# A change to a kernel

A Trainium2 kernel in raw Bass. Each change is traced through the code before it is run; then its result is given, and at the end why.

## The inputs

From the reference program:

~~~python
D_MODEL = 1024
BATCH = 1
SEQ = 512
DEPTH = 1
N_MIXERS = 3
EPS = 1e-6
ATTN_GROUPS = ((128, 1), (512, 4), (2048, 16))
ATTN_N_GROUPS = len(ATTN_GROUPS)
ATTN_HEADS_PER_GROUP = 8
ATTN_HEAD_DIM = 64
ATTN_BLOCK = 128
ATTN_GROUP_WIDTH = ATTN_HEADS_PER_GROUP * ATTN_HEAD_DIM
ATTN_IN_WIDTH = ATTN_N_GROUPS * 3 * ATTN_GROUP_WIDTH
CONV_CHANNELS = D_MODEL
CONV_WIDTH = 31
HGRN_EXPAND = 128
HGRN_HEADS = D_MODEL // HGRN_EXPAND
HGRN_KEY_DIM = HGRN_HEADS * HGRN_EXPAND
HGRN_HEAD_V = D_MODEL // HGRN_HEADS
HGRN_VALUE_DIM = HGRN_HEADS * HGRN_HEAD_V
HGRN_CHUNK = 64
FFN_HIDDEN = 2816
FFN_CONV_WIDTH = 3
N_ATTN_LAYERS = len(range(0, DEPTH, N_MIXERS))
N_CONV_LAYERS = len(range(1, DEPTH, N_MIXERS))
N_HGRN_LAYERS = len(range(2, DEPTH, N_MIXERS))
MEM_LEN = 256
BLOCK = 128
WINDOW = 128
DA_HEADS = 8
DA_HEAD_DIM = 64
DA_V_DIM = 2 * DA_HEAD_DIM
WA_HEADS = 16
WA_KV_HEADS = 4
WA_HEAD_DIM = 64
XA_HEADS = 4
XA_HEAD_DIM = 256
N_BRANCH = 3
IN_W = sum(IN_WIDTHS)
def setup_inputs(seed=0):
    out = dict(first_inputs(seed))
    for name, value in second_inputs(seed + 1).items():
        if name != "x":
            out[name + "_2"] = value
    return out
def setup_inputs(seed=0):
    import zlib
    import numpy as np
    out = dict(_drawn_inputs(seed))
    spreads = {}
    factors = {'mixer_norm': 5.975,
     'ffn_norm': 2.765,
     'attn_q_gain': 8.0,
     'attn_k_gain': 8.0,
     'mem_norm_g_2': 8.0,
     'da_lambda_q1_2': 2.908,
     'da_subln_g_2': 21.504,
     'wa_sink_2': 64.0,
     'ffn_conv_b': 5.329,
     'da_lambda_k2_2': 5.722,
     'w_wa_o_2': 5.561,
     'ffn_norm_g_2': 8.0,
     'w_router_2': 2.784,
     'w_exp_gate_2': 2.791}
    for name, (base, spread) in spreads.items():
        noise = np.random.default_rng([zlib.crc32(name.encode()), seed]).standard_normal(out[name].shape)
        drawn = base * np.exp(spread * noise) if base else spread * noise
        out[name] = __import__('jax').numpy.asarray(drawn.astype(out[name].dtype))
    for name, factor in factors.items():
        out[name] = (out[name] * factor).astype(out[name].dtype)
    return out
~~~

## The kernel

This version passes the check below. Parts that the changes do not touch are left out, as marked.

~~~python
import concourse.bass as bass
from concourse import mybir
from contextlib import ExitStack
S, D, P = 512, 1024, 128
TT, KT = S // P, D // P
EPS = 1e-6
NEG = -1e30
GROUPS, HEADS1, DH = 3, 8, 64
GW = HEADS1 * DH
FH, FB = 2816, 2816 // P
MEM = 256
DA_H, WA_H, WA_KV, XA_H, NB = 8, 16, 4, 4, 3
NE, CAP, FE = 16, 64, 2048
PAIRS, FT = NE // 2, FE // P
NS, SLOT = 8, 2048
ES = 9
ARENA = 31232
RS = 4
HALF = SLOT // 2
# ... lines 20 to 27 left out
NORM_TILES = [TT, MEM // P, TT, TT, TT]
# ... lines 29 to 34 left out
def build(nc, I, out):
# ... lines 36 to 38 left out
    with ctx:
# ... lines 40 to 45 left out
        ring, ring_at = place(sb("ring", [P, NS, SLOT]), NS * SLOT)
# ... lines 47 to 73 left out
        def ar(off, *shape):
            n = 1
            for s in shape:
                n *= s
            v = arena[:, off:off + n]
            if len(shape) == 2:
                v = v.rearrange("p (a b) -> p a b", a=shape[0])
            elif len(shape) == 3:
                v = v.rearrange("p (a b c) -> p a b c", a=shape[0], b=shape[1])
            return v
        def part(name, base, off, *shape):
            return nc.alloc_sbuf_tensor_at(name, [P, *shape], f32r, offset=base + 4 * off)[:]
        w_hi = part("w_hi", ring_at, RS * SLOT, 2, HALF)
        w_lo = part("w_lo", ring_at, RS * SLOT + 2 * HALF, 2, HALF)
        h_hi = part("h_hi", hT_at, 0, KT, S)
        h_lo = part("h_lo", ring_at, RS * SLOT + 4 * HALF, KT, S)
        oT_hi = part("oT_hi", arena_at, 0, 4, S)
        oT_lo = part("oT_lo", arena_at, 2048, 4, S)
        act_hi = part("act_hi", arena_at, 0, FB, S)
        act_lo = part("act_lo", arena_at, 13312, FB, S)
        mem_hi = part("mem_hi", arena_at, 25856, KT, MEM)
        mem_lo = part("mem_lo", arena_at, 27904, KT, MEM)
        br_hi = part("br_hi", arena_at, 4096, KT, S)
        br_lo = part("br_lo", arena_at, 8192, KT, S)
        mg_hi = part("mg_hi", arena_at, 0, KT, S)
        mg_lo = part("mg_lo", arena_at, 27136, KT, S)
        coef_pair = part("coef_pair", arena_at, 23040, S)
        sel_wide = part("sel_wide", arena_at, 23552, GROUPS * HEADS1, 64)
        root_pair = part("root_pair", arena_at, 11264, S)
# ... lines 103 to 150 left out
        xeT = ar(8192, KT, P)
        act_e = [ar(9216, FT, CAP), ar(25600, FT, CAP)]
        Y = ar(10240, D)
        act_tok = ar(11264, FE // 2)
        sg_e = ar(12288, FE)
        OH = ar(14336, TT, P)
        OHg = ar(14848, TT, P)
        ohst = ar(15360, S)
        fing = ar(15872, D)
        iota1 = ar(16896, CAP)
        aff = ar(16960, TT, NE)
        lg = ar(17024, TT, NE)
        slotT = ar(17088, TT, NE)
        small = ar(17152, 16)
        top = ar(17168, CAP)[0:NE]
        junk4 = ohst
        affT = ar(25600, S)[0:NE]
        wk = ar(26112, S)[0:NE]
        ge = ar(13312, 2, TT, NE)
        at_slot = ar(13440, 2, TT, NE)
        half_ssq = ar(13568, 2, TT)
        parts_T = ar(13600, S)
        tri = ar(26624, P)
        ones = ar(26752, P)
        pick = ar(26880, NE)
        hflat = hT[:].rearrange("p k n -> p (k n)")
        eslot = ([ring[:, 6:8, :].rearrange("p s n -> p (s n)"), ar(4096, 2 * SLOT), ar(17408, 2 * SLOT), ar(21504, 2 * SLOT)]
# ... lines 178 to 184 stand in the diff
            return ONCE[n] if n in ONCE else eslot[slot_use(n) % ES]
        def chunk_landed(n):
            if n in ONCE:
                return once_landed[n], 32
            slot, before = slot_use(n) % ES, slot_use(n) // ES
            more = sum(slot_use(m) % ES == slot and m <= n for m in HALVED)
            return elanded[slot], 16 * (before + 1 + more)
        def slot_user_before(n):
            return next(m for m in range(n) if m not in ONCE and slot_use(m) == slot_use(n) - ES)
        mk_kept = nc.dram_tensor("mk_kept", (P, KT, MEM), f32, kind="Internal").ap()
        mv_kept = nc.dram_tensor("mv_kept", (P, 2, D), f32, kind="Internal").ap()
        def pair_view(v):
            return v.rearrange("p t (a c) -> p t a c", a=2)
        landed = [sem(f"landed{i}") for i in range(RS)]
# ... lines 199 to 205 stand in the diff
        consts, masks_done, m2i_ready, m2_ready = sem("consts"), sem("masks_done"), sem("m2i_ready"), sem("m2_ready")
        vec_ps, vec_done = sem("vec_ps"), sem("vec_done")
        n_sq, n_rt, n_xn, n_tp, n_evA, n_evD = (sem(n) for n in ("n_sq", "n_rt", "n_xn", "n_tp", "n_evA", "n_evD"))
        qk_ps, qr_done, sq_done, ssq_ps, rt_done, rr_done, qk_done = (sem(n) for n in ("qk_ps", "qr_done", "sq_done", "ssq_ps", "rt_done", "rr_done", "qk_done"))
        v_ps, v_ev = sem("v_ps"), sem("v_ev")
        mk_ps, mk_ev = sem("mk_ps"), sem("mk_ev")
        s_ps, sm_done, nm_done, p_done, t_ps, pt_done, pv_done, o_ev = (sem(n) for n in ("s_ps", "sm_done", "nm_done", "p_done", "t_ps", "pt_done", "pv_done", "o_ev"))
        r_ps, rowd, rowexp, coef_done, bc_ps, bc_done = (sem(n) for n in ("r_ps", "rowd", "rowexp", "coef_done", "bc_ps", "bc_done"))
        oT_done, oT_high, oT_low = sem("oT_done"), sem("oT_high"), sem("oT_low")
        wo_ps, x1_done = sem("wo_ps"), sem("x1_done")
        f_ps, f_id, conv_done, silu_done, act_done = (sem(n) for n in ("f_ps", "f_id", "conv_done", "silu_done", "act_done"))
        dn_ps, x2_done = sem("dn_ps"), sem("x2_done")
        pj_ps, pjA, pjD = sem("pj_ps"), sem("pjA"), sem("pjD")
        al_done, wal_done = sem("al_done"), sem("wal_done")
        sd_ps, sd_done, dnm_done, de_done, a_done, dt_ps, dpt_done, dpv, dO_ev = (sem(n) for n in ("sd_ps", "sd_done", "dnm_done", "de_done", "a_done", "dt_ps", "dpt_done", "dpv", "dO_ev"))
        lam_sum, lam_exp = sem("lam_sum"), sem("lam_exp")
        on_sq, on_ps, on_rt, on_rr, on_done = (sem(n) for n in ("on_sq", "on_ps", "on_rt", "on_rr", "on_done"))
        sw_ps, sw_done, wnm_done, we_done, aw_done, wt_ps, wpt_done, wpv, wO_ev = (sem(n) for n in ("sw_ps", "sw_done", "wnm_done", "we_done", "aw_done", "wt_ps", "wpt_done", "wpv", "wO_ev"))
        sx_ps, xnm_done, xe1_done, ax_done, xt_ps, xpt_done, xpv, xO_ev = (sem(n) for n in ("sx_ps", "xnm_done", "xe1_done", "ax_done", "xt_ps", "xpt_done", "xpv", "xO_ev"))
        g_ps, g_raw, gsig, m_done, br_high, br_low = (sem(n) for n in ("gate_ps", "gate_raw", "gate_sig", "m_done", "br_high", "br_low"))
        wo2_ps, x3_done = sem("wo2_ps"), sem("x3_done")
        rt_ps, lg_done, lexp, affd, affT_ps, least_d, least_ps = (sem(n) for n in ("rt_ps", "lg_done", "lexp", "affd", "affT_ps", "least_d", "least_ps"))
        half_done, ge_done, cum_ps = sem("half_done"), sem("ge_done"), sem("cum_ps")
        parts_ev, lg_ps = sem("parts_ev"), sem("lg_ps")
        oh_done, ohg_done, og_ps, st_done = (sem(n) for n in ("oh_done", "ohg_done", "og_ps", "st_done"))
        ga_ps, xe_done, sg_done, am_done, tr_done, yA_done, yD_done = (sem(n) for n in ("ga_ps", "xe_done", "sg_done", "am_done", "tr_done", "yA_done", "yD_done"))
        c_ps, cb_done = sem("c_ps"), sem("cb_done")
# ... lines 233 to 250 left out
        def fill_ended(fill, u, part):
            job = fill[u][part] if u >= 0 else ()
# ... lines 253 to 273 left out
        def split_cols(srcs, done, value):
            for i, src in enumerate(srcs):
                for half in range(2):
                    halves.append((len(chunks), cols_half(half), done, value + 2 * i + half + 1))
                chunks.append(src)
        def split_rows(srcs, done, value):
            for i, src in enumerate(srcs):
# ... lines 281 to 283 left out
                chunks.append(src)
        w1, wi, wm = I["attn_w_in"][0], I["w_in_2"][0], I["w_mem_kv_2"][0]
# ... lines 286 to 294 left out
        for half in range(2):
            split_rows(tok_chunks(I["attn_w_out"][0], half * 512, 512, GW // P), wo_ps, 4 * (half + 1))
        stage["ffn"] = len(halves)
        for jj in range(FB // 2):
# ... lines 299 to 301 left out
            for c in (0, FH):
                chunks += col_chunks(I["ffn_w_up"][0], c + 256 * jj, 256)
        split_rows([rows_k(I["ffn_w_down"][0], f, 2, 0, D) for f in range(0, FB, 2)], dn_ps, 8)
# ... lines 305 to 315 left out
        wb = [I["w_da_o_2"][0], I["w_wa_o_2"][0], I["w_xa_o_2"][0]]
# ... lines 317 to 320 left out
        for half in range(2):
            split_rows(tok_chunks(I["w_out_2"][0], 512 * half, 512), wo2_ps, 4 * (half + 1))
# ... lines 323 to 326 left out
        wg_e, wu_e, wd_e = (I[n][0] for n in ("w_exp_gate_2", "w_exp_up_2", "w_exp_down_2"))
# ... lines 328 to 336 left out
        def fills(g):
            if g + 1 < GROUPS:
                todo = [("v", 2 * m + i, part) for m in range(2) for part in range(2) for i in range(2)]
# ... lines 340 to 350 left out
        nbase = [sum(NORM_TILES[:k]) for k in range(6)]
# ... lines 352 to 364 left out
        def _(sp):
            def load_vectors():
                for i, n in enumerate(("mixer_norm", "ffn_norm", "attn_norm_g_2", "mem_norm_g_2", "ffn_norm_g_2")):
                    sp.dma_start(vrow[8 * i:8 * i + 8, 0, :],
                                 I[n][0].rearrange("(k p) -> k p", p=P)).then_inc(in_vec, 16)
                sp.dma_start(vrow[CB:CB + 44, 0, :], I["ffn_conv_b"][0].rearrange("(k p) -> k p", p=P)).then_inc(in_vec, 16)
                sp.dma_start(vrow[0:88, 1, :], I["ffn_conv_w"][0, 0:2].rearrange("a (k p) -> (a k) p", p=P)).then_inc(in_vec, 16)
                sp.dma_start(vrow[0:44, 2, :], I["ffn_conv_w"][0, 2].rearrange("(k p) -> k p", p=P)).then_inc(in_vec, 16)
                for half in range(2):
                    c = slice(64 * half, 64 * half + 64)
                    sp.dma_start(vrow[0:3, 3, c], I["attn_q_gain"][0]).then_inc(in_vec, 16)
                    sp.dma_start(vrow[3:6, 3, c], I["attn_k_gain"][0]).then_inc(in_vec, 16)
                sp.dma_start(vrow[6:7, 3, :], I["da_subln_g_2"]).then_inc(in_vec, 16)
            def load_rest():
                sp.dma_start(memt, I["mem_2"][0].rearrange("(t p) d -> p t d", p=P)).then_inc(in_mem, 16)
                sp.dma_start(wr[:, :, 0:NE], I["w_router_2"][0].rearrange("(k p) e -> p k e", p=P)).then_inc(in_small, 16)
                sp.dma_start(sink[:], I["wa_sink_2"].partition_broadcast(P).rearrange("p a h -> p (a h)")).then_inc(in_small, 16)
            for t in range(TT):
                sp.dma_start(x[:, t, :], I["x"][0, t * P:(t + 1) * P, :]).then_inc(in_x[t], 16)
            for c, src in enumerate(chunks):
                if c == 1:
                    load_vectors()
                if c == RS:
                    load_rest()
                if c >= RS:
                    sp.wait_ge(w_split, split_end[c - RS])
                dst = ring[:, c % RS, :].rearrange("p (k n) -> p k n", k=src.shape[1])
                sp.dma_start(dst, src).then_inc(landed[c % RS], 16)
# ... lines 393 to 398 stand in the diff
                else:
                    e, i = 2 * q + (c - 16) // 4, c % 4
# ... lines 401 to 407 stand in the diff
                else:
                    sp.dma_start(dst, src).then_inc(chunk_landed(n)[0], 16)
            def given_back(n, part=1):
                q, c = n // ECH, n % ECH
                return 48 * q + (4 * (c // 2) + 1 + 2 * part + c % 2 if c < 16 else 32 + 2 * (c - 16) + 1 + part)
            sp.wait_ge(g_ps, 2 * NB * KT)
            expert_chunk(0)
            expert_chunk(1)
            sp.wait_ge(m_done, NB * KT)
            expert_chunk(2)
            expert_chunk(3)
            expert_chunk(7)
            sp.wait_ge(w_split, NH)
            expert_chunk(4)
            expert_chunk(5)
            sp.wait_ge(wo2_ps, 8)
            expert_chunk(6)
            expert_chunk(8)
# ... lines 426 to 432 stand in the diff
                sp.wait_ge(e_chunks, given_back(slot_user_before(n)))
                expert_chunk(n)
            for t in range(TT):
                sp.wait_ge(o_done, t + 1)
                sp.dma_start(out[0, t * P:(t + 1) * P, :], total[:, t, :]).then_inc(out_done, 16)
            sp.wait_ge(out_done, 16 * TT)
        @block.gpsimd
        def _(pool):
            n = [0]
            def link(ins):
                n[0] += 1
                ins.then_inc(pool_c, 1)
                pool.wait_ge(pool_c, n[0])
            at = [0]
            def split(n):
                for i in range(at[0], n):
                    c, view, _, _ = halves[i]
                    if i == 0 or halves[i - 1][0] < c:
                        pool.wait_ge(landed[c % RS], 16 * (c // RS + 1))
                    if i >= 2:
                        pool.wait_ge(halves[i - 2][2], halves[i - 2][3])
                    if i == stage["ffn"] + 1:
                        pool.wait_ge(n_xn, nbase[2] + TT)
                    if i == stage["da"] + 1:
                        pool.wait_ge(n_xn, nbase[3] + TT)
                    by_pool = i + 1 - sum(a <= i for a in by_act)
                    w = view(ring[:, c % RS, :])
                    hi, lo = (v[:, i % 2, :].rearrange("p (k n) -> p k n", k=w.shape[1]) for v in (w_hi, w_lo))
# ... lines 461 to 497 left out
                                allow_small_or_imprecise_dtypes=True))
            link(nc.gpsimd.tensor_scalar(dtmp, dist, 0.0, 2.0, ALU.max, ALU.mult))
            nc.gpsimd.tensor_tensor(dist, dist, dtmp, ALU.subtract).then_inc(al_done, 1)
            split(stage["f1"] + 6)
            wtmp = ar(12672, 384)
            pool.wait_ge(x2_done, 8)
            link(nc.gpsimd.iota(wdist, pattern=[[-1, 384]], base=P, channel_multiplier=1,
                                allow_small_or_imprecise_dtypes=True))
            link(nc.gpsimd.tensor_scalar(wtmp, wdist, 0.0, 2.0, ALU.max, ALU.mult))
            link(nc.gpsimd.tensor_tensor(wdist, wdist, wtmp, ALU.subtract))
            link(nc.gpsimd.affine_select(out=wdist, in_=wdist, compare_op=ALU.is_ge, fill=NEG, base=0,
                                         pattern=[[1, 384]], channel_multiplier=-1))
            nc.gpsimd.affine_select(out=wdist, in_=wdist, compare_op=ALU.is_ge, fill=NEG, base=256,
                                    pattern=[[-1, 384]], channel_multiplier=1).then_inc(wal_done, 1)
            split(NH)
            pool.wait_ge(m_done, NB * KT)
            nc.gpsimd.iota(iota1, pattern=[[1, CAP]], base=1, channel_multiplier=0,
                           allow_small_or_imprecise_dtypes=True)
            link(nc.gpsimd.memset(tri, 1.0))
            link(nc.gpsimd.affine_select(out=tri, in_=tri, compare_op=ALU.is_ge, fill=0.0, base=0,
                                         pattern=[[1, P]], channel_multiplier=-1))
            link(nc.gpsimd.memset(ones, 1.0))
            pool.sem_inc(slots_ready, 1)
            pool.wait_ge(affd, 1)
            link(nc.gpsimd.tensor_tensor(lg, aff, ssq[:].unsqueeze(2).to_broadcast([P, TT, NE]), ALU.mult))
            def gated(q):
                nc.gpsimd.tensor_tensor(pair_view(OHg), pair_view(OH),
                                        lg[:, :, 2 * q:2 * q + 2].unsqueeze(3).to_broadcast([P, TT, 2, CAP]),
# ... lines 526 to 531 stand in the diff
        @block.scalar
        def _(act):
            A = nc.scalar.activation
            F = ACT
            def norm(k, src, xbuf, ready=None):
                if k:
                    act.wait_ge(n_xn, nbase[k])
                for t in range(NORM_TILES[k]):
                    if ready is not None:
                        act.wait_ge(*ready(t))
                    if t:
                        act.wait_ge(n_sq, nbase[k] + t)
                    A(xbuf, src[:, t, :], F.Square, accum_out=ssq[:, t:t + 1]).then_inc(n_sq, 1)
                    act.wait_ge(n_sq, nbase[k] + t + 1)
                    A(ssq[:, t:t + 1], ssq[:, t:t + 1], F.Sqrt, bias=epsb[:], scale=1.0 / D).then_inc(n_rt, 1)
            def norm_hi(k, dst, gain, ntok, kbs=range(KT)):
                for kb in kbs:
                    act.wait_ge(n_tp, 8 * k + kb + 1)
                    if kb == 0 and k:
                        act.wait_ge(n_evD, 8 * k)
                    A(dst[:, kb, :], ps[:, (0 if k < 2 else 4) + kb % 4, 0:ntok], F.Copy,
                      scale=vec[:, gain + kb:gain + kb + 1]).then_inc(n_evA, 1)
            def high_part(i):
                c, view, _, _ = halves[i]
                act.wait_ge(landed[c % RS], 16 * (c // RS + 1))
                if i >= 2:
                    act.wait_ge(halves[i - 2][2], halves[i - 2][3])
                w = view(ring[:, c % RS, :])
                A(w_hi[:, i % 2, :].rearrange("p (k n) -> p k n", k=w.shape[1]), w, F.Copy).then_inc(w_highA, 1)
            def v_out(g, part):
                for t in (2 * part, 2 * part + 1):
# ... lines 563 to 579 left out
            norm(0, x, junk0, lambda t: (in_x[t], 16))
# ... lines 581 to 593 left out
            for g in range(GROUPS):
                L = UB[g + 1] - UB[g]
                for i in range(L + 4):
                    for part in ended(g, i, "v"):
                        v_out(g + 1, part)
# ... lines 599 to 675 left out
            for i, n in enumerate(("da_lambda_q1_2", "da_lambda_k1_2", "da_lambda_q2_2", "da_lambda_k2_2")):
                act.dma_start(lamv[:, i, :], I[n].partition_broadcast(P).rearrange("p a d -> p (a d)")).then_inc(in_small, 16)
# ... lines 678 to 792 left out
                        act.wait_ge(xt_ps, 2 * (u - 1))
                    for qb in range(4):
                        act.wait_ge(xnm_done, 2 * u + qb // 2 + 1)
                        A(xa_p[:, u % 2, qb, :], ps[:, 4 + qb // 2, MEM * (qb % 2):MEM * (qb % 2) + MEM], F.Exp, bias=nmx[:, u % 2, qb:qb + 1],
                          accum_out=lsum[:, u % 2, qb:qb + 1]).then_inc(xe1_done, 1)
                if u:
                    h = u - 1
                    for kb in range(2):
                        act.wait_ge(xt_ps, 2 * h + kb + 1)
                        if h >= 2:
                            act.wait_ge(xpv, 2 * (h - 1))
                        A(xa_pt[:, 2 * (h % 2) + kb, :], ps[:, kb, :], F.Copy).then_inc(xpt_done, 1)
                    for k in (2 * u - 2, 2 * u - 1):
                        act.wait_ge(on_done, k + 1)
                        branch_high(0, k)
            gate_raw(3)
            for n in range(4):
                act.wait_ge(g_raw, n + 1)
                A(sg[:, n, :], sg[:, n, :], F.Sigmoid).then_inc(gsig, 1)
            for n in range(4, NB * KT):
                if n % KT == 0:
                    act.wait_ge(xO_ev, 8)
                    act.wait_ge(g_ps, 2 * n)
                    act.wait_ge(br_low, n)
                    for k in range(KT):
                        branch_high(n // KT, k)
                act.wait_ge(g_ps, 8 * (n // 4) + n % 4 + 1)
                act.wait_ge(m_done, n - 3)
# ... lines 821 to 827 stand in the diff
                    for kb in (0, 2):
                        act.wait_ge(n_tp, 32 + kb + 1)
                        A(hT[:, kb, :], ps[:, kb, :], F.Copy).then_inc(n_evA, 1)
                for t in range(TT):
                    act.wait_ge(x3_done, TT * half + t + 1)
                    if half or t:
                        act.wait_ge(n_sq, nbase[4] + TT * half + t)
                    A(junk4, x[:, t, half * 512:half * 512 + 512], F.Square,
                      accum_out=half_ssq[:, half, t:t + 1]).then_inc(n_sq, 1)
            for kb in (4, 6):
                act.wait_ge(n_tp, 32 + kb + 1)
                A(hT[:, kb, :], ps[:, kb - 4, :], F.Copy).then_inc(n_evA, 1)
            act.wait_ge(half_done, 1)
            A(ssq[:], ssq[:], F.Sqrt, bias=epsb[:], scale=1.0 / D).then_inc(n_rt, 1)
            act.wait_ge(rt_ps, 1)
            A(parts_T, ps[:, 4, :], F.Copy).then_inc(parts_ev, 1)
            A(mx[:, 0, 0:1], epsb[:], F.Exp)
            act.wait_ge(lg_done, 1)
            A(lg, lg, F.Exp).then_inc(lexp, 1)
            for q in range(PAIRS):
                for a in range(2):
                    e = 2 * q + a
                    act.wait_ge(e_chunks, 48 * q + 16 * (a + 1))
                    for i in range(2):
                        if e:
                            act.wait_ge(am_done, 2 * (e - 1) + i + 1)
                        A(sg_e[64:128, i * 1024:i * 1024 + 1024],
                          ps[0:CAP, gate_banks(e) + 2 * i:gate_banks(e) + 2 * i + 2, :].rearrange("p b n -> p (b n)"), F.Silu).then_inc(sg_done, 1)
                if q == PAIRS - 1:
                    A(mx[:, 0, 0:1], epsb[:], F.Sqrt)
                act.wait_ge(og_ps, q + 1)
# ... lines 859 to 864 stand in the diff
                        act.wait_ge(c_ps, 8 * q)
                    A(Y[64 * a:64 * a + 64, 0:512], ps[0:64, down_bank(q, a), :], F.Copy).then_inc(yA_done, 1)
            for t in range(TT):
                if t < 2:
                    act.wait_ge(cb_done, 8 * (PAIRS - 1) + 2 * t + 2)
                else:
                    act.wait_ge(c_ps, 8 * (PAIRS - 1) + 2 * t + 2)
                if t:
                    act.wait_ge(f_sq, t)
                A(act_tok, last_tile(t), F.Square, accum_out=ssq[:, t:t + 1]).then_inc(f_sq, 1)
                act.wait_ge(f_sq, t + 1)
                A(ssq[:, t:t + 1], ssq[:, t:t + 1], F.Sqrt, bias=epsb[:], scale=1.0 / D).then_inc(f_rt, 1)
        @block.vector
        def _(dve):
            V = nc.vector
            n_ = [0]
            def link(ins):
                n_[0] += 1
                ins.then_inc(dve_c, 1)
                dve.wait_ge(dve_c, n_[0])
            for h in range(WA_H):
                V.memset(wq_scale[64 * (h % 2):64 * (h % 2) + 64, h // 2:h // 2 + 1], 0.125 / wa_slope(h))
            dve.wait_ge(m2i_ready, 1)
            link(V.tensor_scalar(m2i, m2i, 3, None, ALU.bitwise_and))
            V.tensor_scalar(mask[:, 3, :], m2i, 0.0, NEG, ALU.is_gt, ALU.mult).then_inc(m2_ready, 1)
            def norm(k, src, dst):
                for t in range(NORM_TILES[k]):
                    dve.wait_ge(n_rt, nbase[k] + t + 1)
                    link(V.reciprocal(rstd[:, t:t + 1], ssq[:, t:t + 1]))
                    V.tensor_scalar(dst[:, t, :], src[:, t, :], rstd[:, t:t + 1], None, ALU.mult).then_inc(n_xn, 1)
            def norm_lo(k, dst, high, gain, ntok, kbs=range(KT)):
                for kb in kbs:
                    dve.wait_ge(n_evA, 8 * k + kb + 1)
                    V.scalar_tensor_tensor(out=dst[:, kb, :], in0=ps[:, (0 if k < 2 else 4) + kb % 4, 0:ntok],
# ... lines 899 to 1204 left out
            dve.wait_ge(n_sq, nbase[4] + 2 * TT)
            V.tensor_tensor(ssq[:], half_ssq[:, 0, :], half_ssq[:, 1, :], ALU.add).then_inc(half_done, 1)
            dve.wait_ge(n_rt, nbase[4] + 1)
            V.reciprocal(rstd[:], ssq[:]).then_inc(n_xn, 1)
            dve.wait_ge(n_xn, nbase[4] + 1)
# ... lines 1210 to 1218 left out
                            ALU.mult).then_inc(affd, 1)
            dve.wait_ge(affT_ps, 1)
            link(V.tensor_copy(affT, ps[0:NE, 5, :]))
            for r in range(8):
                left = wk if r else affT
                best = V.max(out=top[:, 8 * r:8 * r + 8], in_=left)
                if r < 7:
                    link(best)
                    link(V.match_replace(out=wk, in_to_replace=top[:, 8 * r:8 * r + 8], in_values=left, imm_value=-1.0))
            best.then_inc(least_d, 1)
            dve.wait_ge(slots_ready, 1)
            dve.wait_ge(least_ps, 1)
            least = ps[:, 4, 0:NE].unsqueeze(1).to_broadcast([P, TT, NE])
            V.tensor_tensor(ge[:, 0, :, :], aff, least, ALU.is_gt)
            V.tensor_tensor(ge[:, 1, :, :], aff, least, ALU.is_equal).then_inc(ge_done, 1)
            dve.wait_ge(ge_done, 1)
            dve.wait_ge(cum_ps, 1)
            link(V.tensor_tensor(at_slot, ps[:, 5, 0:2 * TT * NE].rearrange("p (a t e) -> p a t e", a=2, t=TT), ge, ALU.mult))
            link(V.tensor_tensor(slotT, at_slot[:, 0, :, :], at_slot[:, 1, :, :], ALU.add))
            def one_hot(q):
                if q:
                    dve.wait_ge(ohg_done, q)
                for ts in (slice(0, 2), slice(2, 4)) if q == 0 else (slice(0, 4),):
                    nt = ts.stop - ts.start
                    link(V.tensor_tensor(pair_view(OH)[:, ts], iota1.unsqueeze(1).unsqueeze(1).to_broadcast([P, nt, 2, CAP]),
                                         slotT[:, ts, 2 * q:2 * q + 2].unsqueeze(3).to_broadcast([P, nt, 2, CAP]),
                                         ALU.is_equal))
# ... lines 1246 to 1252 stand in the diff
            def first_tokens_out():
                for g in range(4):
                    dve.wait_ge(ga_ps, g + 1)
                    gained(2 * g, 2, ps[:, 4 + g, 0:2 * P])
            def tokens_out(q):
                for i in range(2):
                    dve.wait_ge(ga_ps, 2 * q + i + 3)
                    gained(4 * i, 4, ps[:, 6 + i, :])
            def gated_up(e, i):
                dve.wait_ge(sg_done, 2 * e + i + 1)
                if e and i == 0:
                    dve.wait_ge(tr_ps, 2 * e)
                V.tensor_tensor(act_tok[64 * i:64 * i + 64, :],
                                ps[64:128, gate_banks(e) + 2 * i:gate_banks(e) + 2 * i + 2, :].rearrange("p b n -> p (b n)"),
                                sg_e[64:128, i * 1024:i * 1024 + 1024], ALU.mult).then_inc(am_done, 1)
            def combined(q, i):
                t, half = i // 2, i % 2
                before = total if q else x
                cols = slice(half * 512, half * 512 + 512)
                dve.wait_ge(c_ps, 8 * q + i + 1)
                V.tensor_tensor(total[:, t, cols], ps[:, out_bank(q, i), :], before[:, t, cols], ALU.add).then_inc(cb_done, 1)
            first_tokens_out()
            one_hot(1)
            def transposed(e):
                for i in range(2):
                    dve.wait_ge(tr_ps, 2 * e + i + 1)
                    V.tensor_copy(act_e[e % 2].rearrange("p (h j) c -> p j h c", h=2)[:, 4 * i:4 * i + 4, :, :],
                                  ps[:, act_bank(e, i), :].rearrange("p (j h c) -> p j h c", j=4, h=2)).then_inc(tr_done, 1)
            for q in range(PAIRS):
                if q:
                    combined(q - 1, 0)
                    combined(q - 1, 1)
                gated_up(2 * q, 0)
                if q:
                    combined(q - 1, 2)
                    combined(q - 1, 3)
                gated_up(2 * q, 1)
                if q:
                    for i in range(4, 8):
                        combined(q - 1, i)
                transposed(2 * q)
                gated_up(2 * q + 1, 0)
                gated_up(2 * q + 1, 1)
                if q + 1 < PAIRS:
                    tokens_out(q + 1)
                transposed(2 * q + 1)
                if q + 2 < PAIRS:
                    one_hot(q + 2)
                for a in range(2):
                    dve.wait_ge(e_chunks, 48 * q + 32 + 8 * (a + 1))
                    if q:
                        dve.wait_ge(c_ps, 8 * q)
                    V.tensor_copy(Y[64 * a:64 * a + 64, 512:1024], ps[64:128, down_bank(q, a), :]).then_inc(yD_done, 1)
            def normed(t):
                dve.wait_ge(f_rt, t + 1)
                link(V.reciprocal(rstd[:, t:t + 1], ssq[:, t:t + 1]))
                V.scalar_tensor_tensor(out=total[:, t, :], in0=last_tile(t), scalar=rstd[:, t:t + 1], in1=fing,
                                       op0=ALU.mult, op1=ALU.mult).then_inc(o_done, 1)
# ... lines 1311 to 1316 stand in the diff
        def _(pe):
            mm = nc.tensor.matmul
            at = [0]
            def take(k):
                i = at[0]
                at[0] += 1
                pe.wait_ge(w_split, i + 1)
                return tuple(v[:, i % 2, :].rearrange("p (k n) -> p k n", k=k) for v in (w_hi, w_lo))
            def to_features(o, h, ntok=S):
                w = take(KT)
                for k in range(KT):
                    mm(o, w[0][:, k, :], h[0][:, k, 0:ntok], start=(k == 0), stop=False)
                    mm(o, w[0][:, k, :], h[1][:, k, 0:ntok], start=False, stop=False)
                    last = mm(o, w[1][:, k, :], h[0][:, k, 0:ntok], start=False, stop=(k == KT - 1))
                return last
            def to_tokens(outs, toks, h, nk, signal, before=None, between=None, after=None):
                kk = HALF // outs[0].shape[-1]
                for k0 in range(0, nk, kk):
                    w = take(kk)
                    for t, o in enumerate(outs):
                        if k0 == 0 and before is not None:
                            before(t)
                        for k in range(k0, k0 + kk):
                            hi, lo = (toks(v, k, t) for v in h)
                            mm(o, hi, w[0][:, k - k0, :], start=(k == 0), stop=False)
                            mm(o, hi, w[1][:, k - k0, :], start=False, stop=False)
                            last = mm(o, lo, w[0][:, k - k0, :], start=False, stop=(k == nk - 1))
                        if k0 + kk == nk:
                            last.then_inc(signal, 1)
                            if after is not None:
                                after(t)
                    if k0 + kk < nk:
                        last.then_inc(w_used, 1)
                        if between is not None:
# ... lines 1351 to 1353 left out
            def norm_into(o, k, src, ntile, h):
                ntok = ntile * P
                for t in range(ntile):
                    pe.wait_ge(n_xn, nbase[k] + t + 1)
                    for kb in range(4):
                        last = nc.tensor.transpose(ps[:, 4 + kb, t * P:(t + 1) * P], src[:, t, kb * P:(kb + 1) * P], ident[:])
# ... lines 1360 to 1362 left out
                for kb in range(4, KT + 4):
                    pe.wait_ge(n_evD, 8 * k + kb - 3)
                    if kb < KT:
                        for t in range(ntile):
                            last = nc.tensor.transpose(ps[:, 4 + kb % 4, t * P:(t + 1) * P], src[:, t, kb * P:(kb + 1) * P], ident[:])
# ... lines 1368 to 1376 left out
            def v_part(g, half, part):
                if part == 0:
                    v_w[half] = take(2)
                w = v_w[half]
                for t in (2 * part, 2 * part + 1):
                    if half == 0 and g:
                        if part == 0:
# ... lines 1384 to 1395 left out
                if half < 3 and part == 1:
# ... lines 1397 to 1462 left out
            def norm_T(k, src, ntile, kb):
                for t in range(ntile):
                    last = nc.tensor.transpose(ps[:, kb % 4, t * P:(t + 1) * P], src[:, t, kb * P:(kb + 1) * P], ident[:])
# ... lines 1466 to 1605 left out
            for f in range(FB):
                w = take(1)
                pe.wait_ge(act_done, f + 1)
                for t in range(TT) if f else (2, 3, 0, 1):
                    if f == 0 and t == 0:
                        pe.wait_ge(conv_done, 4 * FB)
                    for a_, w_ in ((act_hi, w[0]), (act_hi, w[1]), (act_lo, w[0])):
                        for half in range(2):
                            last = mm(ps[:, 2 * t + half, :], tile_of(a_, f, t), w_[:, 0, half * 512:half * 512 + 512],
                                      start=(f == 0 and a_ is act_hi and w_ is w[0]),
                                      stop=(f == FB - 1 and a_ is act_lo))
                            if f == FB - 1 and a_ is act_lo:
# ... lines 1618 to 1849 left out
            second_half_T(2)
            second_half_T(3)
            pe.wait_ge(in_small, 96)
            for k in range(KT):
                pe.wait_ge(n_evD if k % 2 else n_evA, 32 + k // 2 + 1)
                g = 32 * (k % 4)
                last = mm(ps[g:g + 32, 4, :], wr[:, k, :], hT[:, k, :], start=(k < 4), stop=(k >= 4))
            last.then_inc(rt_ps, 1)
            pe.wait_ge(parts_ev, 1)
            for t in range(TT):
                last = mm(ps[:, 5, t * NE:(t + 1) * NE], parts_T[:, t * P:(t + 1) * P], pick, start=True, stop=True)
            last.then_inc(lg_ps, 1)
            pe.wait_ge(affd, 1)
            for t in range(TT):
                last = nc.tensor.transpose(ps[0:NE, 5, t * P:(t + 1) * P], aff[:, t, :], ident[:])
            last.then_inc(affT_ps, 1)
            pe.wait_ge(least_d, 1)
            nc.tensor.transpose(ps[:, 4, 0:NE], top[:, CAP - 1:CAP].to_broadcast([NE, P]),
                                ident[0:NE, 0:NE]).then_inc(least_ps, 1)
            pe.wait_ge(ge_done, 1)
            cum = ps[:, 5, 0:2 * TT * NE].rearrange("p (a t e) -> p a t e", a=2, t=TT)
            mm(cum, tri, ge, start=True, stop=False)
            for t in range(TT - 1):
                mm(cum[:, :, t + 1:TT, :], ones, ge[:, :, t:t + 1, :].to_broadcast([P, 2, TT - 1 - t, NE]), start=False, stop=False)
            for t in range(TT):
                last = mm(cum[:, 1, :, :], ones, ge[:, 0, t:t + 1, :].to_broadcast([P, TT, NE]), start=False, stop=(t == TT - 1))
            last.then_inc(cum_ps, 1)
            def expert_w(n):
# ... lines 1878 to 1883 stand in the diff
                    pe.wait_ge(*chunk_landed(m))
                return chunk_place(m)[:, part * SLOT:(part + 1) * SLOT]
            def first_tokens_in(*blocks):
                for kb in blocks:
                    for t in range(TT):
                        if kb == 0 and t % 2 == 0:
                            pe.wait_ge(oh_done, t // 2 + 1)
                        last = mm(ps[:, 4 + kb // 2, kb % 2 * P:(kb % 2 + 1) * P],
                                  x[:, t, 2 * P * (kb // 2) + kb % 2:2 * P * (kb // 2 + 1):2],
                                  OH[:, t, :], start=(t == 0), stop=(t == TT - 1))
                    if kb % 2:
                        last.then_inc(ga_ps, 1)
            def tokens_in(q):
                pe.wait_ge(oh_done, q + 2)
                for i in range(2):
                    if q > 1 and i == 0:
                        pe.wait_ge(cb_done, 8 * (q - 1))
                    if q == 1 and i == 0:
                        pe.wait_ge(am_done, 4)
                    if i:
                        pe.wait_ge(st_done, q)
                    for db in range(4):
                        for t in range(TT):
                            kb = 4 * i + db
                            last = mm(ps[:, 6 + i, db * P:(db + 1) * P], x[:, t, 2 * P * (kb // 2) + kb % 2:2 * P * (kb // 2 + 1):2],
                                      OH[:, t, :], start=(t == 0), stop=(t == TT - 1))
                    last.then_inc(ga_ps, 1)
            def gates_in(q):
# ... lines 1912 to 1934 left out
            def gate_up(q, a):
# ... lines 1936 to 1939 left out
                for k in range(KT):
# ... lines 1941 to 1948 left out
                    for c in range(4):
# ... lines 1950 to 1952 left out
                        for i, w in enumerate(ws):
                            last = mm(ps[64 * i:64 * i + 64, gate_banks(e) + c, :], xeT[:, k, a * CAP:(a + 1) * CAP],
                                      w[:, c * 512:c * 512 + 512], start=(k == 0), stop=(k == KT - 1))
                            if c == 3:
                                last.then_inc(e_chunks, 1)
# ... lines 1958 to 1968 left out
            def down(q, a):
# ... lines 1970 to 1972 left out
                for k in range(8):
# ... lines 1974 to 1980 left out
                    last.then_inc(e_chunks, 1)
# ... lines 1982 to 2005 left out
_INS = ["x", "mixer_norm", "ffn_norm", "attn_w_in", "attn_q_gain", "attn_k_gain", "attn_w_out",
# ... lines 2007 to 2009 left out
        "w_router_2", "w_exp_gate_2", "w_exp_up_2", "w_exp_down_2", "final_norm_g_2"]
# ... lines 2011 to 2025 left out
~~~

## The check

Each version is built for the chip and then run in the instruction-level simulator with its race detector on. The run must end, and the outputs must be finite and agree with the reference within bounds. A version can fail by a data race, a semaphore race, a deadlock, NaN or inf, wrong values, a read of memory that it has not written, or a refusal by the build. The simulator fills memory that was never written with NaN and refuses most reads of bytes that still belong to an earlier tile.

## Change 1, to the kernel above

~~~diff
--- before.py
+++ after.py
@@ -178,7 +178,8 @@
                  + [ring[:, i:i + 2, :].rearrange("p s n -> p (s n)") for i in (0, 2, 4)]
                  + [ar(27136, 2 * SLOT), hflat])
         ONCE = {7: ar(9216, 2 * SLOT), 19: ar(0, 2 * SLOT)}
-        HALVED = [n for n in range(10, 26) if n not in ONCE]
+        HALF_ONCE, half_place = 18, ar(14848, SLOT)
+        HALVED = [n for n in range(10, 26) if n not in ONCE and n != HALF_ONCE]
         def slot_use(n):
             return n - sum(m < n for m in ONCE)
         def chunk_place(n):
@@ -199,7 +200,7 @@
         in_x = [sem(f"in_x{t}") for t in range(TT)]
         in_vec, in_small, in_moe, in_mem = sem("in_vec"), sem("in_small"), sem("in_moe"), sem("in_mem")
         elanded = [sem(f"elanded{i}") for i in range(ES)]
-        last_landed, once_landed = in_x[0], {7: in_x[1], 19: in_x[2]}
+        last_landed, once_landed, half_landed = in_x[0], {7: in_x[1], 19: in_x[2]}, in_x[3]
         w_high, w_highA, w_split, w_used = (sem(n) for n in ("w_high", "w_highA", "w_split", "w_used"))
         e_chunks, slots_ready, tr_ps = sem("e_chunks"), sem("slots_ready"), sem("tr_ps")
         pool_c, dve_c = sem("pool_chain"), sem("dve_chain")
@@ -393,6 +394,7 @@
             def expert_chunk(n, part=None):
                 q, c = n // ECH, n % ECH
                 dst = chunk_place(n)
+                landed_ = half_landed if (n, part) == (HALF_ONCE, 0) else chunk_landed(n)[0]
                 if c < 16:
                     e, w, k = 2 * q + c // 8, (wg_e, wu_e)[c % 2], c % 8 // 2
                     src = w[e, 2 * k * P:2 * (k + 1) * P, :].rearrange("(p j) n -> p (j n)", j=2)
@@ -401,7 +403,7 @@
                     src = wd_e[e, i * 4 * P:(i + 1) * 4 * P, :].rearrange("(p j) n -> p (j n)", j=4)
                 if part is not None:
                     cols = slice(part * SLOT, (part + 1) * SLOT)
-                    sp.dma_start(dst[:, cols], src[:, cols]).then_inc(chunk_landed(n)[0], 16)
+                    sp.dma_start(half_place if landed_ is half_landed else dst[:, cols], src[:, cols]).then_inc(landed_, 16)
                 elif n == NEC - 1:
                     sp.dma_start(dst[:, 0:SLOT], src[:, 0:SLOT]).then_inc(chunk_landed(n)[0], 16)
                     sp.dma_start(dst[:, SLOT:2 * SLOT], src[:, SLOT:2 * SLOT]).then_inc(last_landed, 16)
@@ -426,7 +428,10 @@
             sp.wait_ge(rt_ps, 1)
             expert_chunk(9)
             expert_chunk(19)
-            for back, n, part in sorted((given_back(slot_user_before(n), part), n, part) for n in HALVED for part in range(2)):
+            sp.wait_ge(n_sq, nbase[4] + 2 * TT)
+            expert_chunk(HALF_ONCE, 0)
+            halves_asked = [(n, part) for n in HALVED for part in range(2)] + [(HALF_ONCE, 1)]
+            for back, n, part in sorted((given_back(slot_user_before(n), part), n, part) for n, part in halves_asked):
                 sp.wait_ge(e_chunks, back)
                 expert_chunk(n, part)
             for n in range(HALVED[-1] + 1, NEC):
@@ -526,6 +531,8 @@
                                         ALU.mult).then_inc(ohg_done, 1)
             for q in range(PAIRS):
                 pool.wait_ge(oh_done, q + 2)
+                if q == 0:
+                    pool.wait_ge(e_chunks, 32 + 2 * (HALF_ONCE - 16) + 1)
                 if q:
                     pool.wait_ge(og_ps, q)
                 gated(q)
@@ -821,7 +828,6 @@
                 A(sg[:, n % 4, :], ps[:, 2 * (n % 4), :], F.Sigmoid).then_inc(gsig, 1)
             act.wait_ge(x3_done, 1)
             act.dma_start(gain_e[:].rearrange("p (m j) -> p m j", j=2), I["ffn_norm_g_2"][0].rearrange("(m p j) -> p m j", p=P, j=2)).then_inc(in_moe, 16)
-            act.dma_start(fing, I["final_norm_g_2"].partition_broadcast(P)).then_inc(in_moe, 16)
             A(mx[:, 0, 0:1], epsb[:], F.Sqrt)
             for half in range(2):
                 if half:
@@ -859,6 +865,8 @@
                 if q:
                     act.wait_ge(c_ps, 8 * q)
                 A(ohst, ps[:, 7, :], F.Copy).then_inc(st_done, 1)
+                if q == 0:
+                    act.dma_start(fing, I["final_norm_g_2"].partition_broadcast(P)).then_inc(in_moe, 16)
                 for a in range(2):
                     act.wait_ge(e_chunks, 48 * q + 32 + 8 * (a + 1))
                     if q:
@@ -1246,7 +1254,7 @@
                     V.tensor_tensor(OH[:, ts, :], OH[:, ts, :], rstd[:, ts].unsqueeze(2).to_broadcast([P, nt, P]),
                                     ALU.mult).then_inc(oh_done, 1)
             one_hot(0)
-            dve.wait_ge(in_moe, 32)
+            dve.wait_ge(in_moe, 16)
             def gained(kb, n, gathered):
                 V.tensor_tensor(xeT[:, kb:kb + n, :], gathered.rearrange("p (k c) -> p k c", k=n),
                                 gain_e[:, kb:kb + n].unsqueeze(2).to_broadcast([P, n, P]), ALU.mult).then_inc(xe_done, 1)
@@ -1311,6 +1319,7 @@
             for t in range(2):
                 combined(PAIRS - 1, 2 * t)
                 combined(PAIRS - 1, 2 * t + 1)
+            dve.wait_ge(in_moe, 32)
             for t in range(TT):
                 normed(t)
         @block.tensor
@@ -1878,6 +1887,9 @@
                 q, i = n // 48, n % 48
                 c, part = (2 * (i // 4) + i % 2, i // 2 % 2) if i < 32 else (16 + (i - 32) // 2, i % 2)
                 m = ECH * q + c
+                if (m, part) == (HALF_ONCE, 0):
+                    pe.wait_ge(half_landed, 32)
+                    return half_place
                 if m == NEC - 1 and part:
                     pe.wait_ge(last_landed, 32)
                 else:
~~~

### Trace

1. The hunks in order.
- Constants: `HALF_ONCE, half_place = 18, ar(14848, SLOT)`; 18 leaves `HALVED`.
- Semaphores: `half_landed` is `in_x[3]`.
- `expert_chunk`: chunk 18 part 0 goes to `half_place` and counts on `half_landed`.
- SP queue: a wait on `n_sq`, the load of (18, 0), and (18, 1) joins the sorted list.
- Pool: for `q == 0` a wait for `e_chunks` at `32 + 2 * (HALF_ONCE - 16) + 1` before `gated(0)`.
- ACT: the `fing` load moves from after `x3_done` to after the first `st_done`.
- DVE: the first `in_moe` wait falls to 16, and a wait for 32 comes before `normed`.
- PE `expert_w`: (18, 0) waits `half_landed` at 32 and returns `half_place`.

2. Bytes of `half_place`. It spans arena words 14848 to 16896. `OHg` is 14848 to 15360, `ohst` (also `junk4`) 15360 to 15872, `fing` 15872 to 16896, and `iota1` starts at 16896. `OH` ends at 14848. So the new tile covers exactly three existing buffers and neither neighbour. Shape: `[P, 2048]`, the same as `src[:, cols]`.

3. Does anything write those words while the chunk lands? `junk4` is written by eight Squares, each of which increments `n_sq`. SP waits `nbase[4] + 2 * TT`, which is the count after the last of them. That wait closes it for `junk4`. The early `fing` load is gone. `OHg` is guarded by the new Pool wait, and `ohst` follows through `og_ps`, examined below.

4. Semaphore reuse. `in_x[3]` receives 16 from the load of x tile 3 and 16 from the new DMA, so 32 means both landed. The x load was waited for by `norm(0, ...)` long before. For chunk 18 part 1, `chunk_landed(18)` now counts one increment of 16, since `more` no longer counts 18 and only one part goes to the slot. Later users of that slot have the same reduced total. These counts agree.

5. The value in the Pool wait. `32 + 2 * 2 + 1` is 37. In `expert_w`, i = 36 maps to c = 16 + 4 // 2 = 18, part 0. Each `gate_up` increments `e_chunks` 16 times, two per k over eight k, so two calls give 32; `down` adds one per k. Count 37 is therefore the fifth step of `down(0, 0)`, the one that consumes `half_place`. As a release point for the bytes, 37 is right.

6. The question is whether 37 can be reached while `gated(0)` waits for it. Who needs `gated(0)`? It is the instruction with `.then_inc(ohg_done, 1)`, and the Pool loop is its only printed caller. The Pool's first trip passes `oh_done` at 2 (from the two slices of `one_hot(0)`), then stops at `pool.wait_ge(e_chunks, 37)`.

7. The waiters on `ohg_done`. In `one_hot(q)`: `if q: dve.wait_ge(ohg_done, q)`. This protects `OH`, which has one buffer, from being rewritten before `gated(q - 1)` has read it. The DVE calls `first_tokens_out()` and then `one_hot(1)`, both before `for q in range(PAIRS)`. So `one_hot(1)` waits for `ohg_done >= 1` before the DVE reaches any `gated_up` or `transposed`.

8. What does `e_chunks` = 37 need from the DVE? The operands of `down(0, 0)` are the transposed activations `act_e[0]`, written only by `transposed(0)` on the DVE. That call waits `tr_ps` 1 and 2; those transposes read `act_tok`, written by `gated_up(0, 0)` and `gated_up(0, 1)`, also on the DVE. All three stand after `one_hot(1)` in the DVE's stream. The body of `down` and PE's call order are left out, but the data dependence is fixed by the printed writers: five `down` steps cannot correctly precede `act_e[0]`. For `q == 0` there is no earlier content of `act_e[0]` to use.

9. Follow the machine. PE finishes `first_tokens_in`; DVE multiplies the gains and raises `xe_done`. PE runs `gate_up(0, 0)`, raising `e_chunks` to 16, and may run `gate_up(0, 1)` up to 32 if its banks and chunks permit. ACT computes the first Silu for e = 0 and raises `sg_done`. DVE, however, stands in `one_hot(1)` at `ohg_done >= 1` with the value 0. Pool stands at `e_chunks >= 37` with at most 32. PE stands for the transposes or for `act_e[0]`. ACT, at e = 1, waits `am_done` 2(e - 1) + i + 1 = 1, which only `gated_up(0, 0)` gives. SP waits on `e_chunks` too.

10. Can another path break the ring? The value of `ohg_done` comes only from `gated`. The DVE stream is in order, so a later `gated_up` cannot pass a blocked wait; the Trainium skill's page on PSUM states that the VectorE queue is strict FIFO. The ring is Pool (`e_chunks` 37), PE (`act_e[0]`), DVE (`ohg_done` 1), Pool.

11. In the version before, the Pool passed `gated(0)` right after `oh_done` 2, so `ohg_done` reached 1 while PE was gathering tokens, and `one_hot(1)` went through. Only the new line puts `down` in front of it.

12. Remaining places. The `fing` DMA on ACT would be issued after the Copy into `ohst`, itself after `og_ps` 1, hence after the Pool wait and after the read of `half_place`; `in_moe` at 16 then means only `gain_e` had landed, and 32 before `normed` covers `fing`. SP's sorted list still rises in `e_chunks`. No earlier failure is visible there, and none of these operands is illegal for its engine.

13. Weighing. The memory layout, counts and landing waits of the new half chunk hold. The Pool wait closes a cycle with `one_hot(1)` on every schedule, independent of where PE places its left-out calls. The run is expected to stop with Pool, DVE, PE, ACT and SP all waiting, before any output is stored.

Verdict before the run: it deadlocks (chance of passing: 3 in 100).

### Result

The version deadlocked.

~~~text
DeadlockException: Deadlock detected!
simulate(): machine quiescent with 28 timeline(s) still parked — deadlock:
  core 0 I-13765: parked on SemWait { wait: SyncWait { sync_type: semaphore, id: 244, ant_name: Some("am_done"), wait_mode: sem_ge_imm, wait_value: Some(2), wait_reg: None }, receive_overhead_ns: 29 }
  core 0 I-1776: parked on SemWait { wait: SyncWait { sync_type: semaphore, id: 125, ant_name: Some("e_chunks"), wait_mode: sem_ge_imm, wait_value: Some(37), wait_reg: None }, receive_overhead_ns: 35 }
  core 0 I-3409: parked on SemWait { wait: SyncWait { sync_type: semaphore, id: 125, ant_name: Some("e_chunks"), wait_mode: sem_ge_imm, wait_value: Some(32), wait_reg: None }, receive_overhead_ns: 4 }
[cut]
~~~

## Trying a fix

Steps 6 to 10 found it: `e_chunks` 37 is the new Pool wait before `gated(0)`, while `am_done` 2 and `e_chunks` 32 starve behind `one_hot(1)`. The cut message leaves out `ohg_done`. `OHg` must leave `half_place`; only the later `ohst` copy should wait.

~~~diff
--- before.py
+++ after.py
@@ -155,5 +155,5 @@
         sg_e = ar(12288, FE)
         OH = ar(14336, TT, P)
-        OHg = ar(14848, TT, P)
+        OHg = ar(26624, TT, P)
         ohst = ar(15360, S)
         fing = ar(15872, D)
@@ -532,6 +532,4 @@
             for q in range(PAIRS):
                 pool.wait_ge(oh_done, q + 2)
-                if q == 0:
-                    pool.wait_ge(e_chunks, 32 + 2 * (HALF_ONCE - 16) + 1)
                 if q:
                     pool.wait_ge(og_ps, q)
@@ -865,4 +863,6 @@
                 if q:
                     act.wait_ge(c_ps, 8 * q)
+                if q == 0:
+                    act.wait_ge(e_chunks, 32 + 2 * (HALF_ONCE - 16) + 1)
                 A(ohst, ps[:, 7, :], F.Copy).then_inc(st_done, 1)
                 if q == 0:
~~~

`OHg` takes words 26624 to 27136, over `tri`, `ones` and `pick`, whose printed readers end by `cum_ps`, before `oh_done` 2. So `gated(0)` runs freely and `one_hot(1)` passes. The risk is the ACT wait: `tokens_in(1)` needs `st_done` 1, so five steps of `down(0, 0)` must precede its second half in the left-out order of PE. That order is likely, since `down(0, 0)` needs only `transposed(0)`. A left-out user of the moved words is less likely. Chance of passing: 70 in 100.

The patched version passed the check.

The run confirms that the ring is open: `one_hot(1)` still waits for `gated(0)`, but `gated(0)` no longer waits for count 37. It was not repeated on a chip. The patch cures the fault and keeps the early half chunk. It takes words 26624 to 27136 for `OHg`, and no run tested whether the ACT wait is needed alone. That five steps of `down(0, 0)` may come first was a guess at PE's left-out order, which the pass bears out. Those steps need their weight chunks landed as well as `transposed(0)`.

## Why change 1 failed

The deciding rule is in the code: an in-order stream may not wait for an event that needs its own later instructions. Before the change the Pool loop held `gated(0)` only for `oh_done` at 2, which `one_hot(0)` supplies. A chip would hang too, since the Trainium skill's PSUM page makes the VectorE and GpSimdE queues strict FIFO; not run there.

The trace in hindsight. The forecast was right, by the real cause. Step 8 decided it, and steps 7 and 9 close the ring.

One step is inexact: step 2's "exactly three existing buffers" misses `act_lo`, printed at arena words 13312 to 24576, which also covers `half_place`. It belongs to the first feed-forward, which is over before the `n_sq` count that SP waits for, so no harm follows. Step 9 is incomplete on ACT: "waits `am_done` 2(e - 1) + i + 1 = 1" gives the correct value, but `act.wait_ge(e_chunks, 48 * q + 16 * (a + 1))` comes first for e = 1. I-3409 is likely parked there, so the count stayed below 32, within the step's "at most 32".

PE's order and the bodies of `down` and `gates_in` are left out; steps 8, 9 and 12 rest partly on data dependence. The patched version leaves `half_place`, its landing counts and the late `fing` load as they are, which bears out step 4 for the check. It moves `OHg` out of the tile, so of steps 2 and 3 it does not test what concerns `OHg`.

To carry over. When a wait is added before an instruction, to lend out a buffer or for any other reason, list who waits on the semaphores that this instruction and the later ones of its stream raise, directly or through further waits, and check whether any such waiter stands, in its engine's stream, ahead of work that the new wait's count needs.
